# A change to a kernel

A Trainium2 kernel in raw Bass. Each change is traced through the code before it is run; then its result is given, and at the end why.

## The inputs

From the reference program:

~~~python
D_MODEL = 1024
BATCH = 1
SEQ = 512
DEPTH = 2
D_MIX = D_MODEL
D_CONV = D_MIX // 4
D_LRU = D_MIX // 4
D_ATTN = D_MIX // 2
CONV_KERNEL = 31
LRU_HEADS = 4
LRU_HEAD_DIM = D_LRU // LRU_HEADS
LRU_CONV = 4
LRU_C = 8.0
HEAD_DIM = 64
N_Q_HEADS = D_ATTN // HEAD_DIM
N_KV_HEADS = 2
GQA_REP = N_Q_HEADS // N_KV_HEADS
KV_DIM = N_KV_HEADS * HEAD_DIM
WINDOW = 128
BLOCK = 128
REL_BUCKETS = 32
REL_MAX_DIST = 128
D_FF = 2816
ALPHA = (2.0 * DEPTH) ** 0.25
BETA = (8.0 * DEPTH) ** -0.25
LN_EPS = 1e-5
D_IN = 2 * D_CONV + 2 * D_LRU + D_ATTN + 2 * KV_DIM
DEPTH_2 = 1
CTX_LEN = 256
GRID_W = 64
CHUNK = 128
ROWS_PER_CHUNK = CHUNK // GRID_W
EPS = 1e-6
SSD_HEAD_DIM = 64
SSD_HEADS = D_MODEL // SSD_HEAD_DIM
SSD_WIDTH = SSD_HEADS * SSD_HEAD_DIM
SSD_GROUPS = 4
SSD_STATE = 128
SSD_CONV = 3
DT_MIN = 0.001
DT_MAX = 0.1
GN = SSD_GROUPS * SSD_STATE
N_XBC = SSD_WIDTH + 2 * GN
N_SCAN = N_XBC + 2 * SSD_HEADS
MLP_WIDTH = D_MODEL
MLP_GROUP_DIM = 128
N_EXPERTS = 16
def setup_inputs(seed=0):
    out = dict(first_inputs(seed))
    for name, value in second_inputs(seed + 1).items():
        if name != "x":
            out[name + "_2"] = value
    return out
def setup_inputs(seed=0):
    import zlib
    import numpy as np
    out = dict(_drawn_inputs(seed))
    spreads = {}
    factors = {'lru_bx': 8.0, 'attn_sinks': 6.59, 'c_ctx_2': 2.76, 'd_skip_2': 8.0}
    for name, (base, spread) in spreads.items():
        noise = np.random.default_rng([zlib.crc32(name.encode()), seed]).standard_normal(out[name].shape)
        drawn = base * np.exp(spread * noise) if base else spread * noise
        out[name] = __import__('jax').numpy.asarray(drawn.astype(out[name].dtype))
    for name, factor in factors.items():
        out[name] = (out[name] * factor).astype(out[name].dtype)
    return out
~~~

## The kernel

This version passes the check below. Parts that the changes do not touch are left out, as marked.

~~~python
import concourse.bass as bass
from concourse import mybir
from contextlib import ExitStack
import numpy as np
def first_block_program(nc, d, mem):
    f32 = mybir.dt.float32
    ALU, ACT, AX = mybir.AluOpType, mybir.ActivationFunctionType, mybir.AxisListType
    ALPHA = (2.0 * 2) ** 0.25
    L, KT, FT, T = 2, 8, 22, 512
    HEADS, WIN = 8, 128
    SLOTS, HT, HK = 4, T // 2, FT // 2
    ctx = ExitStack()
    with ctx:
        arena, psum, scratch = mem["arena"], mem["psum"], mem["scratch"]
        cursor = [0]
        def place(*shape):
            size = int(np.prod(shape))
# ... lines 18 to 20 left out
            if len(shape) == 2:
                return v.rearrange("p (a b) -> p a b", b=shape[1])
            if len(shape) == 3:
                return v.rearrange("p (a b c) -> p a b c", b=shape[1], c=shape[2])
            return v
        def sem(name):
            return mem["sem"](name)
# ... lines 28 to 39 left out
        params = place(L * CL)
        cur = place(CL)
        lam_y, lam_z, lam_q, lam_s = place(L, 2), place(L, 2), place(L, 2), place(L, 2)
        sinks = place(L * HEADS)
        gate_w = place(4, 128)
        band = place(HEADS, 2 * WIN)
        acc = place(T)
        junk = place(1)
        dsq, vstd, rstd = place(128), place(128), place(128)
        eps_ln, eps_conv = place(1), place(1)
        silu_c = place(2, KT)
        ada_slot = place(KT, 128)
        ada_prod = place(2, KT, 128)
        ada_acc = place(2, 128)
        ones_col = place(1)
        mx, nmx, esink, esum, rsum = (place(2, HEADS) for _ in range(5))
        hid_at = cursor[0]
        hid = place(7, HK, HT)
        blocks = [place(5, HT) for _ in range(2)]
        end = cursor[0]
        cursor[0] = hid_at
        sg = place(2, T)
        gelu_b = place(2, T)
        qT = place(4, T)
        kT = place(T)
        v_tok = place(4, 128)
        r_gate, i_gate, decay, mult = (place(2, T) for _ in range(4))
        conv = place(2, T)
        conv_sq = place(2, T)
        conv_rstd = place(T)
        yT = place(KT, T)
        prob = [place(HEADS, 2 * WIN) for _ in range(2)]
        probT = place(HEADS, 2, WIN)
        cursor[0] = max(cursor[0], end)
        x_tok = yT.rearrange("p a b -> p (a b)").rearrange("p (t n) -> p t n", n=KT * 128)
        rows = prob[0].rearrange("p a b -> p (a b)")[:, 0:768].rearrange("p (a b) -> p a b", b=128)
        onehot = prob[1].rearrange("p a b -> p (a b)")[:, 0:WIN]
        relb = prob[1].rearrange("p a b -> p (a b)")[:, WIN:WIN + HEADS]
        erow = place(3 * WIN)
        r_flat = rT.rearrange("p a b -> p (a b)")
        x_sum = r_flat.rearrange("p (c k h t) -> p c k h t", c=2, k=4, h=2)
        cpad = r_flat[:, 0:2 * (30 + T)].rearrange("p (a b) -> p a b", a=2)
        lpad = r_flat[:, 1084:1084 + 2 * (3 + T)].rearrange("p (a b) -> p a b", a=2)
        xc = r_flat[:, 2114:2114 + 2 * T].rearrange("p (a b) -> p a b", a=2)
        def bank(b):
            return psum[:, b, :]
        def w_blocks(slot, n):
            return ring[slot][:, 0:n * 512].rearrange("p (d k f c) -> p d k f c", d=2, f=2, c=128)
        def w_sums(side, n):
            return wsum[side][:, 0:n * 384].rearrange("p (s k c) -> p s k c", s=3, c=128)
        T1, B11, T3, B21, B22, T2, T4 = range(7)
        LNG, LNB, CB, CG, CBB, LW, LB, BA, BX, LAM, CW, C8, NC8 = (
            0, 24, 48, 50, 52, 54, 62, 64, 66, 68, 70, 132, 134)
        def col(c):
            return cur[:, c:c + 1]
        x_in, rows_in, oh_in, sink_in, e_out, band_in = map(sem, (
            "x_in", "rows_in", "oh_in", "sink_in", "e_out", "band_in"))
        consts, x_tr, par_tr, par_ok, e_mm, e_ok, y_exp, y_in, lam_ok = map(sem, (
            "consts", "x_tr", "par_tr", "par_ok", "e_mm", "e_ok", "y_exp", "y_in", "lam_ok"))
        ada_in, ada_prods, ada_ready, silu_ok, par2_ok = map(sem, (
            "ada_in", "ada_prods", "ada_ready", "silu_ok", "par2_ok"))
        w_ready = [sem(f"w_ready{i}") for i in range(SLOTS)]
        bank_free = [sem("bank_free0"), sem("bank_free1")]
        set_free = [sem("set_free0"), sem("set_free1")]
        unit_done, x_ready, silu_done = sem("unit_done"), sem("x_ready"), sem("silu_done")
        sums_ready, xs_ready, hid_ready, first_ready, r_ready = map(sem, (
            "sums_ready", "xs_ready", "hid_ready", "first_ready", "r_ready"))
        cur_ready = sem("cur_ready")
        acc_ready, centre_done, diff_ready, sq_ready, delta_done, delta_sq, var_done, small_var, std_ready = map(
            sem, ("acc_ready", "centre_done", "diff_ready", "sq_ready", "delta_done", "delta_sq",
                  "var_done", "small_var", "std_ready"))
        rstd_small, rstd_done, norm_ready = map(sem, ("rstd_small", "rstd_done", "norm_ready"))
        gw_ready, gw_used, xc_ready, gate_mm, gates_ready, decay_ready, m2_ready, mult_ready = map(
            sem, ("gw_ready", "gw_used", "xc_ready", "gate_mm", "gates_ready", "decay_ready",
                  "m2_ready", "mult_ready"))
        conv_ready, cmean_done, cdiff, csq, cvar_done, cstd, cnorm, y_act, y_dve = map(sem, (
            "conv_ready", "cmean_done", "cdiff", "csq", "cvar_done", "cstd", "cnorm", "y_act",
            "y_dve"))
        s_done, s_used, max_ready, exp_ready, prob_ready, tr_done, pt_ready, o_done, o_used = map(
            sem, ("s_done", "s_used", "max_ready", "exp_ready", "prob_ready", "tr_done",
                  "pt_ready", "o_done", "o_used"))
        UP, OUT = HK, 14
        PARTS = ((0, 3), (3, 3), (6, 3), (9, 2))
        DOWN = 4 * len(PARTS)
        FFN_U, MIX_U = 2 * UP + DOWN, OUT + KT
        LAYER_U = 2 * FFN_U + MIX_U
        def ffn_at(f):
            return f // 2 * LAYER_U + f % 2 * (FFN_U + MIX_U)
        def mix_at(l):
            return l * LAYER_U + FFN_U
        def loads_of(g):
            return 3 if g % LAYER_U in range(FFN_U + OUT, FFN_U + MIX_U) else 2
        def landed(g):
            return 16 * sum(loads_of(h) for h in range(g % SLOTS, g + 1, SLOTS))
        NORM_ORDER = (0, 4, 1, 5, 2, 6, 3, 7)
        NORM_AT = (0, 4, 0, 4, 4, 0)
        def set_at(f, m):
            return 4 * ((m + (f == 2)) % 2)
        MIX = [("a", 0), ("g", 0), ("a", 1), ("g", 1), ("xb", 0), ("xb", 1), ("gb", 0), ("gb", 1),
               ("k", 0), ("v", 0), ("q", 0), ("q", 1), ("q", 2), ("q", 3)]
        COLS = {"a": 0, "g": 256, "xb": 512, "gb": 768, "k": 1536, "v": 1664}
        block = ctx.enter_context(nc.Block())
        @block.sync
        def _(sp):
            sp.dma_start(x_tok, d["x"][0].rearrange("(t p) n -> p t n", p=128)).then_inc(x_in, 16)
            def tiles(w):
                return w.rearrange("(k p) c -> p k c", p=128)
            def ada_load(a):
                sp.wait_ge(ada_prods, a + 1)
                sp.dma_start(ada_slot, tiles(d["ada_w_2"][0, :, bass.ds(a * 128, 128)])).then_inc(ada_in, 16)
            def up_load(l, s, name, i, g, slot, waits):
                if waits:
                    sp.wait_ge(unit_done, g - SLOTS + 1)
                to = w_blocks(slot, 4).rearrange("p d k f c -> p (d k) f c")
                for half in range(2):
                    cols = bass.ds((i + half * UP) * 128, 128)
                    sp.dma_start(to[:, :, half, :], tiles(d[name][l, s, :, cols])).then_inc(w_ready[slot], 16)
            def first_loads():
# ... lines 158 to 171 stand in the diff
                def pair(i, g, slot, waits):
                    ada_load(i + f * 12)
                    up_load(l, s, "ffn_w_gate", i, g, slot % SLOTS, waits)
                    up_load(l, s, "ffn_w_up", i, g + 1, (slot + 1) % SLOTS, waits)
                if f == 0:
                    first_loads()
                else:
                    pair(0, at, at, True)
                    pair(1, at + 2, at + 2, True)
                with sp.Fori(1, UP // 2) as i:
                    for p in range(2):
                        pair(i * 2 + p, i * 4 + (at + 2 * p), at + 2 * p, True)
                if f == 0:
                    sp.wait_ge(e_out, 16)
                    sp.dma_start(band, bass.AP(scratch.tensor, scratch.offset + WIN - 1,
                                               [[3 * WIN - 1, 128], [128 * 3 * WIN, HEADS], [1, 2 * WIN]]))\
                      .then_inc(band_in, 16)
                pair(UP - 1, at + 2 * UP - 2, at + 2 * UP - 2, True)
                ada_load(f * 12 + UP)
                for u in range(DOWN):
                    g = at + 2 * UP + u
                    q, (k0, n) = u // 4, PARTS[u % 4]
                    sp.wait_ge(unit_done, g - SLOTS + 1)
                    to = w_blocks(g % SLOTS, n).rearrange("p d k f c -> p d k (f c)")
                    for half in range(2):
                        r = (half * HK + k0) * 128
                        sp.dma_start(to[:, half, :, :],
                                     tiles(d["ffn_w_down"][l, s, r:r + n * 128, q * 256:q * 256 + 256]))\
                          .then_inc(w_ready[g % SLOTS], 16)
            for l in range(L):
                ffn_loads(2 * l)
                if l:
                    sp.wait_ge(gw_used, l)
                sp.wait_ge(consts, 1)
                for a, name in enumerate(("lru_wa", "lru_wx")):
                    for half in range(2):
                        part = slice(64 * half, 64 * half + 64)
                        src = d[name][l].rearrange("(t f) i j -> f i t j", f=2)[half]
                        sp.dma_start(gate_w[part, 2 * a:2 * a + 2, part], src).then_inc(gw_ready, 16)
                for n, (kind, t) in enumerate(MIX):
                    g = mix_at(l) + n
                    slot = g % SLOTS
                    sp.wait_ge(unit_done, g - SLOTS + 1)
                    to = ring[slot][:, 0:KT * 128].rearrange("p (k c) -> p k c", c=128)
                    if kind == "q":
                        for h in range(2):
                            c = 1024 + 64 * (t + 4 * h)
                            sp.dma_start(to[:, :, 64 * h:64 * h + 64], tiles(d["w_in"][l, :, c:c + 64]))\
                              .then_inc(w_ready[slot], 16)
                    else:
                        c = COLS[kind] + 128 * t
                        for h in range(2):
                            sp.dma_start(to[:, 4 * h:4 * h + 4, :],
                                         tiles(d["w_in"][l, 512 * h:512 * h + 512, c:c + 128]))\
                              .then_inc(w_ready[slot], 16)
                for i in range(KT):
                    g = mix_at(l) + OUT + i
                    slot = g % SLOTS
                    sp.wait_ge(unit_done, g - SLOTS + 1)
                    to = ring[slot][:, 0:KT * 128].rearrange("p (k c) -> p k c", c=128)
                    cols = slice(i * 128, i * 128 + 128)
                    sp.dma_start(to[:, 0:4, :], tiles(d["w_out"][l, 0:512, cols])).then_inc(w_ready[slot], 16)
                    for h in range(2):
                        src = d["w_out"][l, 512 + 256 * h:768 + 256 * h, cols]
                        sp.dma_start(to[64 * h:64 * h + 64, 4:8, :],
                                     src.rearrange("(j p) c -> p j c", p=64)).then_inc(w_ready[slot], 16)
                ffn_loads(2 * l + 1)
        @block.gpsimd
        def _(pool):
            pool.memset(gate_w, 0.0)
            pool.memset(onesD, 1.0 / 1024)
            pool.memset(ones256, 1.0 / 256)
            pool.memset(ones768, 1.0 / 768)
            pool.memset(eps_ln, 1e-5 / ALPHA ** 2)
            pool.memset(row_of, 0.0)
            pool.memset(eps_conv, 1e-5)
            pool.memset(ones_col, 1.0)
            pool.memset(ada_acc, 0.0)
            pool.memset(ident, 0.0)
            pool.drain()
            for g in range(4):
                pool.memset(row_of[32 * g:32 * g + 1, g, :], 1.0)
            pool.drain()
            pool.affine_select(out=ident, in_=ident, compare_op=ALU.not_equal, fill=1.0, base=0,
# ... lines 256 to 261 stand in the diff
                pool.wait_ge(ada_in, a * 16 + 16)
                pool.wait_ge(ada_ready, a + 1)
                for w in range(2):
                    last = pool.tensor_tensor(ada_prod[:, w, :, :], ada_slot,
                                              silu_c[:, w, :].unsqueeze(2).to_broadcast([128, KT, 128]),
                                              ALU.mult)
                last.then_inc(ada_prods, 1)
            def sum_tiles(l, n):
                for i in range(3):
                    if n == 1:
                        pool.wait_ge(bank_free[0], l * 11 + 7 + i + 1)
                        pool.wait_ge(bank_free[1], l * 11 + 7 + i + 1)
                    else:
                        pool.wait_ge(r_ready, l * 8 + n // 2 * 4 + i + 1)
                    if i == 0:
                        pool.tensor_tensor(acc, rT[:, 0, :], rT[:, 1, :], ALU.add)
                    else:
                        for k in (2 * i, 2 * i + 1):
                            pool.drain()
                            last = pool.tensor_tensor(acc, acc, rT[:, k, :], ALU.add)
                last.then_inc(acc_ready, 1)
            for l in range(L):
                for n in range(3):
                    if n != 1:
                        with pool.Fori(0, UP + 1) as i:
                            ada_products(i + (2 * l + n // 2) * 12)
                    sum_tiles(l, n)
        @block.tensor
        def _(pe):
            pe.sem_inc(set_free[0], 1)
            pe.wait_ge(consts, 1)
            pe.wait_ge(x_in, 16)
            for j, k in enumerate(NORM_ORDER):
                if j >= 2:
                    pe.wait_ge(x_ready, j - 1)
                for t in range(4):
                    mm = pe.transpose(bank(6 + j % 2)[:, t * 128:(t + 1) * 128],
                                      x_tok[:, t, k * 128:(k + 1) * 128], ident)
                mm.then_inc(x_tr, 1)
            pe.wait_ge(rows_in, 16 * (11 * L + 9))
            for l in range(L):
                pe.transpose(psum[:, 4, l * 132:l * 132 + 70], rows[0:70, 2 * l, :], ident[0:70, 0:70])
                mm = pe.transpose(psum[:, 4, l * 132 + 70:l * 132 + 132], rows[0:62, 2 * l + 1, :],
                                  ident[0:62, 0:62])
            pe.transpose(psum[:, 4, 264:376], rows[0:112, 4, :], ident[0:112, 0:112])
            mm = pe.transpose(psum[:, 4, 376:424], rows[0:48, 5, :], ident[0:48, 0:48])
            mm.then_inc(par_tr, 1)
            pe.wait_ge(oh_in, 32)
            pe.matmul(psum[0:HEADS, 5, 0:WIN], relb[0:32, :], onehot[0:32, :], start=True, stop=True)\
              .then_inc(e_mm, 1)
            def norm_centre(n):
                pe.wait_ge(acc_ready, n + 1)
                pe.matmul(bank(NORM_AT[n]), ones768, acc, start=True, stop=True).then_inc(centre_done, 1)
            def norm_stats(n):
                at = NORM_AT[n]
                def small(b, tile, start, stop):
                    for g in range(4):
                        mm = pe.matmul(psum[32 * g:32 * g + 32, at + b, 0:128], onesD[:, 0:32],
                                       tile[:, g * 128:g * 128 + 128], start=start, stop=stop)
                    return mm
                for k in range(6):
                    if k % 2 == 0:
                        pe.wait_ge(sq_ready, n * 5 + k // 2 + 1)
                    small(2, xT[:, k, :], k == 0, False)
                pe.wait_ge(diff_ready, n * 4 + 4)
                pe.matmul(bank(at + 1), onesD, rT[:, 6, :], start=True, stop=False)
                pe.matmul(bank(at + 1), onesD, rT[:, 7, :], start=False, stop=True).then_inc(delta_done, 1)
                small(3, rT[:, 6, :], True, False)
                small(3, rT[:, 7, :], False, True).then_inc(delta_done, 1)
                for k in (6, 7):
                    pe.wait_ge(sq_ready, n * 5 + k - 2)
                    mm = small(2, xT[:, k, :], False, k == 7)
                mm.then_inc(var_done, 1)
                pe.wait_ge(rstd_small, n + 1)
                for g in range(4):
                    mm = pe.matmul(psum[:, at + 3, g * 128:g * 128 + 128], row_of[:, g, :], rstd,
                                   start=True, stop=True)
                mm.then_inc(rstd_done, 1)
            def ada_column(a, b0):
                pe.wait_ge(ada_ready, a + 2)
                for w in range(2):
                    pe.matmul(psum[:, b0 + 3, HT + w:HT + w + 1], ada_acc[:, w, :], ones_col,
                              start=False, stop=True, skip_group_check=True)
            def products(b0, wv, sv, k, right, first, last):
                left = ((0, 0, wv[:, 0, k, 0, :], B11), (0, HT, wv[:, 1, k, 0, :], B21),
                        (3, 0, sv[:, 2, k, :], B22), (1, 0, sv[:, 1, k, :], T2),
                        (1, HT, wv[:, 1, k, 1, :], T4), (2, 0, sv[:, 0, k, :], T1),
                        (2, HT, wv[:, 0, k, 1, :], T3))
                for b, c, w, x in left:
                    mm = pe.matmul(psum[:, b0 + b, c:c + HT], w, right(x), start=(first and c == 0),
                                   stop=last, skip_group_check=True)
                return mm
            def up_unit(f, m, slot, k_waits, column):
# ... lines 355 to 396 left out
            def scores(l, n):
# ... lines 398 to 401 left out
                first = 0 if n else WIN
# ... lines 403 to 445 left out
                            if kind == "v":
                                mm = pe.matmul(bank(side)[:, t * 128:(t + 1) * 128],
                                               xT[:, k, t * 128:(t + 1) * 128], w[:, k, :],
                                               start=(j == 0), stop=(j == KT - 1))
                            else:
                                mm = pe.matmul(bank(side), w[:, k, :], xT[:, k, :],
                                               start=(j == 0), stop=(j == KT - 1))
                    mm.then_inc(unit_done, 1)
                pe.wait_ge(xc_ready, l + 1)
                pe.wait_ge(gw_ready, l * 64 + 64)
                for a in range(2):
                    for t in range(2):
                        mm = pe.matmul(bank(4 + 2 * a + t), gate_w[:, 2 * a + t, :], xc[:, t, :],
                                       start=True, stop=True)
                mm.then_inc(gate_mm, 1)
                pe.wait_ge(conv_ready, l + 1)
                for t in range(2):
                    mm = pe.matmul(bank(2), ones256, conv[:, t, :], start=(t == 0), stop=(t == 1))
                mm.then_inc(cmean_done, 1)
                for t in range(2):
                    pe.wait_ge(csq, l * 2 + t + 1)
                    mm = pe.matmul(bank(3), ones256, conv_sq[:, t, :], start=(t == 0), stop=(t == 1))
                mm.then_inc(cvar_done, 1)
                pe.wait_ge(bank_free[0], l * 11 + 7)
                pe.wait_ge(bank_free[1], l * 11 + 7)
                pe.wait_ge(cstd, l + 1)
                scores(l, 0)
                for n in range(4):
                    if n < 3:
                        scores(l, n + 1)
                    attend(l, n)
                pe.sem_inc(gw_used, 1)
                for i in range(KT):
                    side, g = i % 2, mix_at(l) + OUT + i
                    pe.wait_ge(w_ready[g % SLOTS], landed(g))
                    pe.wait_ge(bank_free[side], l * 11 + 7 + i // 2)
                    if i == KT - 1:
                        norm_centre(l * 3 + 1)
                    if i == 0:
                        pe.wait_ge(o_used, l * 4 + 4)
                        pe.wait_ge(y_act, l * 2 + 2)
                        pe.wait_ge(y_dve, l * 2 + 2)
                    for k in range(KT):
                        mm = pe.matmul(bank(side), ring[g % SLOTS][:, k * 128:(k + 1) * 128],
                                       yT[:, k, :], start=(k == 0), stop=(k == KT - 1))
                    mm.then_inc(unit_done, 1)
                norm_stats(l * 3 + 1)
            for l in range(L):
                ffn(2 * l)
                mixer(l)
# ... lines 496 to 502 stand in the diff
                                 d[name][l].rearrange("s (k p) -> (s k) p", p=128)).then_inc(rows_in, 16)
                    at += 24
                for name in ("conv_dw_b", "conv_ln_g", "conv_ln_b", "lru_conv_w", "lru_conv_b",
                             "lru_ba", "lru_bx", "lru_lambda"):
                    n = 8 if name == "lru_conv_w" else 2
                    src = (d[name][l].rearrange("s (k p) -> (s k) p", p=128) if n == 8
                           else d[name][l].rearrange("(k p) -> k p", p=128))
                    act.dma_start(rows[at:at + n, 2 * l, :], src).then_inc(rows_in, 16)
# ... lines 511 to 524 stand in the diff
            act.wait_ge(par2_ok, 1)
            act.activation(silu_c.rearrange("p w k -> p (w k)"), params2[:, 0:16], ACT.Silu)\
# ... lines 527 to 532 stand in the diff
                    act.wait_ge(diff_ready, n * 4 + p + 1)
                    act.activation(xT[:, 2 * p:2 * p + 2, :], rT[:, 2 * p:2 * p + 2, :], ACT.Square)\
                       .then_inc(sq_ready, 1)
            def norm(n, g):
                act.wait_ge(diff_ready, n * 4 + 4)
                for k in (6, 7):
                    act.activation(xT[:, k, :], rT[:, k, :], ACT.Square).then_inc(sq_ready, 1)
                act.wait_ge(delta_done, n * 2 + 2)
                act.activation(dsq, psum[:, NORM_AT[n] + 3, 0:128], ACT.Square).then_inc(delta_sq, 1)
                act.wait_ge(small_var, n + 1)
                act.activation(vstd, vstd, ACT.Sqrt, bias=eps_ln).then_inc(std_ready, 1)
                for j, k in enumerate(NORM_ORDER):
                    act.wait_ge(norm_ready, n * KT + j + 1)
                    act.activation(xT[:, k, :], rT[:, k, :], ACT.Identity, bias=col(LNB + g + k),
                                   scale=col(LNG + g + k)).then_inc(x_ready, 1)
            def ffn(f):
                at = ffn_at(f)
                def first_product(m, g, b0):
                    act.wait_ge(unit_done, g + 1)
                    act.copy(blocks[m][:, 4, :], psum[:, b0, 0:HT]).then_inc(first_ready, 1)
                def pair(i, g):
                    first_product(0, g, set_at(f, 0))
                    act.wait_ge(set_free[0], i + (f * 13 + 2))
                    act.activation(blocks[0][:, 0:4, :], blocks[0][:, 0:4, :], ACT.Silu).then_inc(silu_done, 1)
                    first_product(1, g + 1, set_at(f, 1))
                with act.Fori(0, UP) as i:
                    pair(i, i * 2 + at)
                n = f // 2 * 3 + f % 2 * 2
                act.activation(junk, eps_ln, ACT.Sqrt)
                for q in range(4):
                    if q == 3:
                        early_squares(n)
                    first_product(q % 2, at + 2 * UP + 4 * q + 3, set_at(f, q % 2))
                norm(n, f % 2 * 16)
            def exps(l, n):
                act.wait_ge(max_ready, l * 4 + n + 1)
                first = 0 if n else WIN
                for h in range(HEADS):
                    p = prob[n % 2][:, h, first:]
                    act.activation(p, p, ACT.Exp, bias=nmx[:, n % 2, h:h + 1],
                                   accum_out=esum[:, n % 2, h:h + 1])
                act.activation(esink[:, n % 2, :], esink[:, n % 2, :], ACT.Exp).then_inc(exp_ready, 1)
            def copies(l, n):
                for r in range(4):
                    act.wait_ge(tr_done, l * 16 + n * 4 + r + 1)
                    first = 0 if n else 1
                    src = psum[:, 2 + r % 2, :].rearrange("p (h f q) -> p h f q", f=2, q=128)
                    act.copy(probT[:, 2 * r:2 * r + 2, first:, :], src[:, :, first:, :])\
                       .then_inc(pt_ready, 1)
                act.wait_ge(o_done, l * 4 + n + 1)
                act.copy(yT[:, 4:8, n * 128:(n + 1) * 128],
                         psum[:, n % 2, :].rearrange("p (j q) -> p j q", q=128)).then_inc(o_used, 1)
            def mixer(l):
# ... lines 586 to 619 left out
                for t in range(2):
                    act.wait_ge(cnorm, l * 2 + t + 1)
                    act.activation(yT[:, t, :], conv[:, t, :], ACT.Silu, bias=col(CBB + t))\
# ... lines 623 to 628 left out
                act.activation(junk, eps_ln, ACT.Sqrt)
                early_squares(l * 3 + 1)
                norm(l * 3 + 1, 8)
            for l in range(L):
# ... lines 633 to 637 left out
        def _(dve):
# ... lines 639 to 647 left out
            def early_diffs(n):
                dve.drain()
                dve.wait_ge(centre_done, n + 1)
                centre = bank(NORM_AT[n]).unsqueeze(1).to_broadcast([128, 2, T])
# ... lines 652 to 654 left out
            def norm(n, f):
                centre = bank(NORM_AT[n]).unsqueeze(1).to_broadcast([128, 2, T])
# ... lines 657 to 660 left out
                of_delta = bank(NORM_AT[n] + 1).unsqueeze(1).to_broadcast([128, 2, T])
# ... lines 662 to 683 left out
            def put_modulation(a, b):
                dve.tensor_tensor(mod[:, bass.ds(a + 1, 1), :].rearrange("p a b -> p (a b)"),
                                  psum[:, b, HT:HT + 2],
                                  params2[:, bass.ds(a + 16, 1)].to_broadcast([128, 2]), ALU.add)
# ... lines 688 to 706 left out
            def collect(m, ready, b0):
# ... lines 708 to 710 left out
                dve.tensor_tensor(out[:, 0:5:4, :], out[:, 4:5, :].to_broadcast([128, 2, HT]), ps[:, 1:3, :],
                                  ALU.add)
                dve.drain()
                dve.tensor_tensor(out[:, 1:4:2, :], out[:, 4:5, :].to_broadcast([128, 2, HT]), ps[:, 4:6, :],
# ... lines 715 to 717 left out
                dve.tensor_tensor(out[:, 2:4, :], out[:, 3:4, :].to_broadcast([128, 2, HT]), ps[:, 3:5, :],
# ... lines 719 to 775 left out
            def scores(l, n):
                b, first = n % 2, 0 if n else WIN
# ... lines 778 to 788 left out
            def normalise(l, n):
                b, first = n % 2, 0 if n else WIN
# ... lines 791 to 796 left out
                dve.tensor_tensor(p, p, rsum[:, b, :].unsqueeze(2).to_broadcast([128, HEADS, 256 - first]),
                                  ALU.mult).then_inc(prob_ready, 1)
            def taps(out, pad, n, w, bias):
                for c in range(n):
                    for t in range(2):
                        src = pad[:, t, c:c + T]
                        if c == 0:
                            last = dve.tensor_scalar(out[:, t, :], src, col(w + t), col(bias + t),
                                                     ALU.mult, ALU.add)
                        else:
                            last = dve.scalar_tensor_tensor(out=out[:, t, :], in0=src,
# ... lines 808 to 813 left out
            def mixer(l):
                if l == 0:
                    dve.wait_ge(sink_in, 16)
                    dve.wait_ge(band_in, 16)
                sink_of[0] = sinks[:, l * HEADS:(l + 1) * HEADS]
# ... lines 819 to 874 left out
            dve.memset(erow[0:HEADS, :], -1e30)
# ... lines 876 to 885 left out
            dve.tensor_copy(erow[0:HEADS, WIN:2 * WIN], psum[0:HEADS, 5, 0:WIN]).then_inc(e_ok, 1)
# ... lines 887 to 915 left out
            dve.wait_ge(consts, 1)
            dve.drain()
            dve.sem_inc(ada_ready, 1)
            for l in range(L):
# ... lines 920 to 924 left out
def second_mixer_program(nc, d, mem):
    f32 = mybir.dt.float32
    ALU, ACT, AX = mybir.AluOpType, mybir.ActivationFunctionType, mybir.AxisListType
    KT, T, C = 8, 512, 256
# ... lines 929 to 933 left out
    with ctx:
        arena, psum = mem["arena"], mem["psum"]
        cursor = [0]
        def place(*shape):
            size = int(np.prod(shape))
# ... lines 939 to 941 left out
            if len(shape) == 2:
                return v.rearrange("p (a b) -> p a b", b=shape[1])
            if len(shape) == 3:
                return v.rearrange("p (a b c) -> p a b c", b=shape[1], c=shape[2])
            return v
        def sem(name):
            return mem["sem"]("m_" + name)
# ... lines 949 to 979 left out
        before = arena[:, scan_at:scan_at + 4096]
# ... lines 981 to 991 left out
        ln_w, ln_b, bs_bc = tail[:, 0:1024], tail[:, 1024:2048], tail[:, 2048:3072]
# ... lines 993 to 1006 left out
        names = ("ctx_in small_in wdt_in ones_ok consts ctx_tr ctx_t a_exp "
# ... lines 1008 to 1013 left out
        s = {n: sem(n) for n in names}
        w_ready = [sem("w_ready0"), sem("w_ready1")]
        bank_free = [sem("bank_free0"), sem("bank_free1")]
# ... lines 1017 to 1020 left out
        def _(sp):
# ... lines 1022 to 1039 left out
            sp.dma_start(d_all, d["d_skip_2"][0].partition_broadcast(128)).then_inc(s["small_in"], 16)
            sp.dma_start(dt_bias, d["dt_bias_2"][0].rearrange("a h -> (a h)").partition_broadcast(128))\
              .then_inc(s["small_in"], 16)
            sp.dma_start(a_neg, d["a_log_2"][0].rearrange("a h -> (a h)").partition_broadcast(128))\
# ... lines 1044 to 1060 left out
            for to, name in ((ln_w, "sgu_ln_w_2"), (ln_b, "sgu_ln_b_2")):
                sp.dma_start(to, d[name][0].partition_broadcast(128)).then_inc(s["ln_in"], 16)
            sp.dma_start(bs_bc, d["b_s_2"][0].rearrange("g i -> (g i)").partition_broadcast(128))\
# ... lines 1064 to 1076 left out
        def _(pool):
# ... lines 1078 to 1096 left out
            pool.sem_inc(s["consts"], 1)
            for n in range(NT * G):
                c, g, b = n // G, n % G, n % 2
                ct = xbc[:, CM + g, c * CH:(c + 1) * CH].unsqueeze(1).to_broadcast([128, 4, CH])
# ... lines 1101 to 1104 left out
                dtb = dt[:, c, H + 4 * g:H + 4 * g + 4].unsqueeze(2).to_broadcast([128, 4, CH])
# ... lines 1106 to 1111 left out
        def _(pe):
# ... lines 1113 to 1191 left out
            pe.wait_ge(s["consts"], 1)
# ... lines 1193 to 1205 left out
            def bcasts(n):
# ... lines 1207 to 1214 left out
                for way, tri in ((0, tri_f), (1, tri_b)):
                    for h in range(4):
                        col = dta[:, c, H * way + 4 * g + h:H * way + 4 * g + h + 1]
                        mm = pe.matmul(psum[:, 2 + 3 * b + way, h * CH:(h + 1) * CH],
                                       col.to_broadcast([128, 128]), tri, start=True, stop=True)
# ... lines 1220 to 1313 left out
        def _(act):
# ... lines 1315 to 1330 left out
            def scan_units(pair0, n, pad, width, dst, tile0=0):
                with act.Fori(0, n) as i:
# ... lines 1333 to 1335 left out
                    for side in range(2):
                        act.wait_ge(s["conv_done"], (i + (pair0 - CTX)) * 2 + side + 1)
                        act.activation(dst[:, bass.ds(i * 2 + (tile0 + side), 1), :].rearrange("p a b -> p (a b)"),
                                       cv[:, side, 0:width], ACT.Silu,
# ... lines 1340 to 1420 left out
            for n in range(8):
# ... lines 1422 to 1424 left out
                act.activation(z_s[:, n % 2, :], bank(n % 2), ACT.Silu).then_inc(bank_free[n % 2], 1)
# ... lines 1426 to 1437 left out
        def _(dve):
            for k in range(KT):
                dve.tensor_tensor(sq_l[:, k, :], res[:, k, :], res[:, k, :], ALU.mult).then_inc(s["sql_ready"], 1)
            n1 = params[:, PN1:PN1 + KT].unsqueeze(2).to_broadcast([128, KT, 2])
# ... lines 1442 to 1449 left out
            for src, dst, r, which, n_ready in ((c_in, xm_c, rstd_c, 1, s["nc_ready"]),
                                                (res, xm, rstd, 0, s["nl_ready"])):
                for k in range(KT):
                    dve.scalar_tensor_tensor(out=dst[:, k, :], in0=src[:, k, :],
# ... lines 1454 to 1461 left out
            def time_steps(call, t0, n):
                x, e, z, q, p = (v[:, t0:t0 + n, :] for v in (dt, dt_y, dt_z, dt_q, dt_s))
                bias = dt_bias.unsqueeze(1).to_broadcast([128, n, 32])
# ... lines 1465 to 1489 left out
                dve.tensor_tensor(dta[:, t0:t0 + n, :], x, a_neg.unsqueeze(1).to_broadcast([128, n, 32]),
# ... lines 1491 to 1517 left out
            def weigh(k):
# ... lines 1519 to 1521 left out
                w = w_end[:, t, H * way:H * way + H].unsqueeze(2).to_broadcast([128, H, 64])
                dve.tensor_tensor(heads(xw[:, k % 2, :]), heads(x_tok[:, t % NT, :]), w, ALU.mult)\
                   .then_inc(s["xw_ready"], 1)
            def pass_state(k):
                way, t, a, b = all_steps[k]
                old, new = state[way][:, a, :], state[way][:, b, :]
                dec = c_dec[:, t, H * way:H * way + H].unsqueeze(2).to_broadcast([128, H, 64])
# ... lines 1529 to 1540 left out
            dve.wait_ge(s["consts"], 1)
# ... lines 1542 to 1559 left out
            def masked(n):
# ... lines 1561 to 1564 left out
                for m, at, mask in ((df, 2 + 3 * b, mask_f), (db, 3 + 3 * b, mask_b)):
                    last = dve.tensor_tensor(m[:, b, :, :], psum[:, at, :].rearrange("p (h i) -> p h i", i=CH),
                                             mask.unsqueeze(1).to_broadcast([128, 4, CH]), ALU.add)
                last.then_inc(s["tm_ready"], 1)
            def combine(n):
# ... lines 1570 to 1572 left out
                dve.tensor_tensor(m, m, dt[:, c, 4 * g:4 * g + 4].unsqueeze(2).to_broadcast([128, 4, CH]),
# ... lines 1574 to 1578 left out
                dve.tensor_tensor(m, m, psum[:, 4 + 3 * b, 0:CH].unsqueeze(1).to_broadcast([128, 4, CH]),
# ... lines 1580 to 1610 left out
            def gate_u(g):
                dve.wait_ge(s["mix_done"], g + 1)
                bias = bs_bc[:, g * CH:(g + 1) * CH].unsqueeze(1).to_broadcast([128, NT, CH])
# ... lines 1614 to 1638 left out
            dve.tensor_tensor(v_tok, v_tok, ln_b.unsqueeze(1).to_broadcast([128, NT, 1024]), ALU.add)\
# ... lines 1640 to 1667 left out
def experts_program(nc, d, mem):
    f32 = mybir.dt.float32
    ALU, ACT, AX = mybir.AluOpType, mybir.ActivationFunctionType, mybir.AxisListType
    KT, T, NT, E, CAP, D = 8, 512, 4, 16, 64, 1024
    PAIRS, SLOTS = E // 2, 12
    ctx = ExitStack()
    with ctx:
        arena, psum = mem["arena"], mem["psum"]
        cursor = [0]
        def place(*shape):
            size = int(np.prod(shape))
# ... lines 1679 to 1681 left out
            if len(shape) == 2:
                return v.rearrange("p (a b) -> p a b", b=shape[1])
            if len(shape) == 3:
                return v.rearrange("p (a b c) -> p a b c", b=shape[1], c=shape[2])
# ... lines 1686 to 1716 left out
        junk = hid[:, 0:T]
# ... lines 1718 to 1726 left out
        s = {n: mem["sem"]("e_" + n) for n in (
            "consts const_in ws_ready sq_act sq_dve router_in lt_done lg_ok rstd_ok fstd_tr var_done std_ready n_ready xf_ready logit_done aff_sub aff_exp "
# ... lines 1729 to 1731 left out
        w_ready = [mem["sem"](f"e_w_ready{i}") for i in range(SLOTS)]
        block = ctx.enter_context(nc.Block())
        @block.sync
        def _(sp):
            sp.dma_start(w_router, d["router_w_2"][0].rearrange("(k p) e -> p k e", p=128))\
              .then_inc(s["router_in"], 16)
            sp.dma_start(slot_iota, d["slot_iota"].partition_broadcast(128)).then_inc(s["const_in"], 16)
            sp.dma_start(slot_of_part, d["slot_of_partition"]).then_inc(s["const_in"], 16)
            sp.dma_start(pair_rows, d["pair_selector"]).then_inc(s["const_in"], 16)
            sp.dma_start(final_w, d["final_norm_w_2"].partition_broadcast(128)).then_inc(s["const_in"], 16)
            with sp.Fori(0, PAIRS) as q:
                for u in range(3 * KT):
                    name, k = ("w_gate_2", "w_up_2", "w_down_2")[u // KT], u % KT
                    sp.wait_ge(s["unit_used"], q * (3 * KT) + (u + 1))
                    src = d[name][0, bass.ds(q * 2, 2), k * 128:(k + 1) * 128, :]
                    sp.dma_start(ring[u % SLOTS], src.rearrange("e p c -> p e c"))\
# ... lines 1748 to 1753 left out
        def _(pool):
# ... lines 1755 to 1758 left out
            pool.sem_inc(s["consts"], 1)
# ... lines 1760 to 1763 left out
        def _(pe):
            pe.sem_inc(s["unit_used"], SLOTS)
            pe.sem_inc(s["y_free"], 1)
            pe.wait_ge(s["consts"], 1)
# ... lines 1768 to 1889 left out
        def _(act):
            for k in range(0, KT, 2):
                act.activation(squares[:, k, :], res[:, k, :], ACT.Square).then_inc(s["sq_act"], 1)
            act.wait_ge(s["consts"], 1)
# ... lines 1894 to 1909 left out
            def pair(q, first, more):
# ... lines 1911 to 1915 left out
                act.activation(hid, psum[:, 0:2, :].rearrange("p b c -> p (b c)"), ACT.Silu)\
# ... lines 1917 to 1937 left out
        def _(dve):
# ... lines 1939 to 1943 left out
            dve.tensor_tensor(w_scaled, w_router, nscale.unsqueeze(2).to_broadcast([128, KT, E]), ALU.mult)\
# ... lines 1945 to 1961 left out
            dve.tensor_tensor(aff, logits, amax.unsqueeze(2).to_broadcast([128, NT, E]), ALU.subtract)\
# ... lines 1963 to 1968 left out
            dve.tensor_tensor(aff, aff, asum.unsqueeze(2).to_broadcast([128, NT, E]), ALU.mult)\
# ... lines 1970 to 1981 left out
            dve.wait_ge(s["consts"], 1)
# ... lines 1983 to 1991 left out
            for e0, e1 in ((0, 2), (2, E)):
                for t in range(NT):
                    last = dve.tensor_tensor(one_hot[:, t, e0 * CAP:e1 * CAP].rearrange("p (e c) -> p e c", c=CAP),
                                             slot_iota.unsqueeze(1).to_broadcast([128, e1 - e0, CAP]),
                                             slot_tok[:, t, e0:e1].unsqueeze(2).to_broadcast([128, e1 - e0, CAP]),
# ... lines 1997 to 2007 left out
            def pair(q, first, more):
# ... lines 2009 to 2022 left out
                dve.scalar_tensor_tensor(out=junk, in0=psum[:, 3, :], scalar=1.0, in1=scatter,
# ... lines 2024 to 2041 left out
_INS = ("x rel_bias ln_g ln_b ffn_w_gate ffn_w_up ffn_w_down w_in conv_dw_w conv_dw_b conv_ln_g conv_ln_b "
        "lru_conv_w lru_conv_b lru_wa lru_ba lru_wx lru_bx lru_lambda attn_sinks w_out c_2 ctx_2 c_ctx_2 "
        "ada_w_2 ada_b_2 norm1_w_2 norm2_w_2 w_in_2 conv_w_2 conv_b_2 dt_bias_2 a_log_2 d_skip_2 "
        "ssd_norm_w_2 sgu_ln_w_2 sgu_ln_b_2 w_s_2 b_s_2 w_pa_2 w_pb_2 w_o_2 router_w_2 w_gate_2 w_up_2 "
        "w_down_2 final_norm_w_2").split()
def shape_constants():
# ... lines 2048 to 2050 left out
    onehot = (np.arange(32)[:, None] == bucket[None, :]).astype(np.float32)
    part = np.arange(128)
    selector = (np.arange(16)[:, None, None] == 2 * np.arange(8)[None, :, None] + part // 64)
    return {"bucket_onehot": onehot, "slot_iota": np.arange(64, dtype=np.float32),
            "slot_of_partition": (part % 64).astype(np.float32)[:, None],
            "pair_selector": selector.astype(np.float32)}
def build(nc, d):
    f32 = mybir.dt.float32
    size = 53000
    scratch = nc.dram_tensor("band_scratch", (8, 128, 384), f32, kind="Internal").ap()
    d["res_scratch"] = nc.dram_tensor("residual_scratch", (128, 8, 512), f32, kind="Internal").ap()
    with ExitStack() as ctx:
        mem = {"arena": ctx.enter_context(nc.sbuf_tensor("arena", [128, size], f32)),
               "psum": ctx.enter_context(nc.psum_tensor("psum", [128, 8, 512], f32)),
               "scratch": scratch, "size": size}
        for program in (first_block_program, second_mixer_program, experts_program):
            sems = []
            def sem(name):
                sems.append(nc.alloc_semaphore(name))
                return sems[-1]
            mem["sem"] = sem
# ... lines 2072 to 2074 left out
def kernel(**inputs):
# ... lines 2076 to 2079 left out
    for name, a in [(n, inputs[n]) for n in _INS] + list(shape_constants().items()):
        a = np.ascontiguousarray(a)
        arrays[f"in_{name}_dram"] = a
        d[name] = nc.dram_tensor(f"in_{name}_dram", a.shape, mybir.dt.from_np(a.dtype),
# ... lines 2084 to 2088 left out
~~~

## The check

Each version is built for the chip and then run in the instruction-level simulator with its race detector on. The run must end, and the outputs must be finite and agree with the reference within bounds. A version can fail by a data race, a semaphore race, a deadlock, NaN or inf, wrong values, a read of memory that it has not written, or a refusal by the build. The simulator fills memory that was never written with NaN and refuses most reads of bytes that still belong to an earlier tile. The race detector takes semaphore waits and drains, with what follows from them, as order. Queue order serves between TensorE's matmuls and transposes, except in the row-tile case below; on another engine it does not order a compute instruction's write after an earlier compute instruction's read, whatever the distance. It also counts as data races, when nothing orders them, two engines on one PSUM bank and 32-partition quadrant, reads included; two matmuls from different row tiles of one tiling mode into one bank and quadrant; and two Pool instructions in which different Q7 cores both read or both write the same 16 partitions, the cores being counted from each operand's start partition. A wait on an engine's compute instruction covers its earlier compute instructions. Most reads of SBUF or PSUM bytes last written under another tensor's name are refused, padding included.

## Change 1, to the kernel above

~~~diff
--- before.py
+++ after.py
@@ -158,14 +158,8 @@
                 for i in range(2):
                     up_load(0, 0, "ffn_w_gate", i, 2 * i, 2 * i, False)
                     up_load(0, 0, "ffn_w_up", i, 2 * i + 1, 2 * i + 1, False)
-                sp.dma_start(onehot[0:32, :], d["bucket_onehot"]).then_inc(oh_in, 16)
-                sp.dma_start(relb[0:32, :], d["rel_bias"]).then_inc(oh_in, 16)
-                ada_load(0)
-                sp.dma_start(sinks, d["attn_sinks"].rearrange("l h -> (l h)").partition_broadcast(128))\
-                  .then_inc(sink_in, 16)
-                sp.wait_ge(e_ok, 1)
-                sp.dma_start(scratch, erow[0:HEADS, :].unsqueeze(1).to_broadcast([HEADS, 128, 3 * WIN]))\
-                  .then_inc(e_out, 16)
+                    if i == 0:
+                        ada_load(0)
                 ada_load(1)
             def ffn_loads(f):
                 l, s, at = f // 2, f % 2, ffn_at(f)
@@ -256,6 +250,29 @@
                                pattern=[[-1, 128]], channel_multiplier=1)
             pool.drain()
             pool.sem_inc(consts, 1)
+            for l in range(1, L):
+                at = 0
+                for name in ("ln_g", "ln_b"):
+                    pool.dma_start(rows[at:at + 24, 2 * l, :],
+                                 d[name][l].rearrange("s (k p) -> (s k) p", p=128)).then_inc(rows_in, 16)
+                    at += 24
+                for name in ("conv_dw_b", "conv_ln_g", "conv_ln_b", "lru_conv_w", "lru_conv_b",
+                             "lru_ba", "lru_bx", "lru_lambda"):
+                    n = 8 if name == "lru_conv_w" else 2
+                    src = (d[name][l].rearrange("s (k p) -> (s k) p", p=128) if n == 8
+                           else d[name][l].rearrange("(k p) -> k p", p=128))
+                    pool.dma_start(rows[at:at + n, 2 * l, :], src).then_inc(rows_in, 16)
+                    at += n
+                pool.dma_start(rows[0:62, 2 * l + 1, :],
+                             d["conv_dw_w"][l].rearrange("s (k p) -> (s k) p", p=128)).then_inc(rows_in, 16)
+            at = 0
+            for name, n in (("c_2", 8), ("c_ctx_2", 8), ("ada_b_2", 48), ("norm1_w_2", 8), ("norm2_w_2", 8),
+                            ("conv_b_2", 16), ("ssd_norm_w_2", 8), ("final_norm_w_2", 8)):
+                v = d[name] if len(d[name].shape) == 1 else d[name][0]
+                pool.dma_start(rows[at:at + n, 4, :], v.rearrange("(k p) -> k p", p=128)).then_inc(rows_in, 16)
+                at += n
+            pool.dma_start(rows[0:48, 5, :], d["conv_w_2"][0].rearrange("s (k p) -> (s k) p", p=128))\
+              .then_inc(rows_in, 16)
             pool.sem_inc(ada_prods, 1)
             pool.wait_ge(silu_ok, 1)
             def ada_products(a):
@@ -496,7 +513,12 @@
                 ffn(2 * l + 1)
         @block.scalar
         def _(act):
-            for l in range(L):
+            act.activation(junk, eps_ln, ACT.Silu)
+            act.dma_start(onehot[0:32, :], d["bucket_onehot"]).then_inc(oh_in, 16)
+            act.dma_start(relb[0:32, :], d["rel_bias"]).then_inc(oh_in, 16)
+            act.dma_start(sinks, d["attn_sinks"].rearrange("l h -> (l h)").partition_broadcast(128))\
+              .then_inc(sink_in, 16)
+            for l in range(1):
                 at = 0
                 for name in ("ln_g", "ln_b"):
                     act.dma_start(rows[at:at + 24, 2 * l, :],
@@ -511,14 +533,6 @@
                     at += n
                 act.dma_start(rows[0:62, 2 * l + 1, :],
                              d["conv_dw_w"][l].rearrange("s (k p) -> (s k) p", p=128)).then_inc(rows_in, 16)
-            at = 0
-            for name, n in (("c_2", 8), ("c_ctx_2", 8), ("ada_b_2", 48), ("norm1_w_2", 8), ("norm2_w_2", 8),
-                            ("conv_b_2", 16), ("ssd_norm_w_2", 8), ("final_norm_w_2", 8)):
-                v = d[name] if len(d[name].shape) == 1 else d[name][0]
-                act.dma_start(rows[at:at + n, 4, :], v.rearrange("(k p) -> k p", p=128)).then_inc(rows_in, 16)
-                at += n
-            act.dma_start(rows[0:48, 5, :], d["conv_w_2"][0].rearrange("s (k p) -> (s k) p", p=128))\
-              .then_inc(rows_in, 16)
             for j, k in enumerate(NORM_ORDER):
                 act.wait_ge(x_tr, j + 1)
                 act.copy(xT[:, k, :], bank(6 + j % 2)).then_inc(x_ready, 1)
@@ -527,6 +541,9 @@
                .then_inc(silu_ok, 1)
             act.wait_ge(y_in, 1)
             act.activation(lam_y, lam_y, ACT.Exp).then_inc(y_exp, 1)
+            act.wait_ge(e_ok, 1)
+            act.dma_start(scratch, erow[0:HEADS, :].unsqueeze(1).to_broadcast([HEADS, 128, 3 * WIN]))\
+               .then_inc(e_out, 16)
             act.wait_ge(consts, 1)
             def early_squares(n):
                 for p in range(3):
~~~

### Trace

1. Hunks in diff order.
 - Sync, `first_loads`: the `onehot`, `relb` and `sinks` loads, the `e_ok` wait and the `scratch` store leave. `ada_load(0)` moves between the i = 0 and i = 1 weight loads. Touches `oh_in`, `sink_in`, `e_ok`, `e_out`, `ada_in`, `w_ready[0..3]`.
 - Pool: after `pool.sem_inc(consts, 1)`, DMAs for l = 1 into `rows[.., 2, :]` and `rows[0:62, 3, :]`, then the second program's parameters into `rows[.., 4, :]` and `rows[0:48, 5, :]`, all on `rows_in`.
 - Scalar, start: new `act.activation(junk, eps_ln, ACT.Silu)`, the three small loads, and the parameter loop cut to `range(1)`.
 - Scalar: the `rows` 4 and 5 loads leave.
 - Scalar, after `y_exp`: `wait_ge(e_ok, 1)` and the `scratch` store with `e_out`.

2. Sync hunk. `ada_load(0)` starts with `sp.wait_ge(ada_prods, a + 1)`, so it needs `ada_prods` >= 1. That comes from `pool.sem_inc(ada_prods, 1)`, which now follows Pool's DMAs. Pool waits on nothing before it, so SP goes on. The i = 1 loads fill slots 2 and 3, after slots 0 and 1 as before. `ada_load(1)` needs `ada_prods` >= 2, which is product 0. Product 0 needs `silu_ok`, `ada_in` >= 16 and `ada_ready` >= 1. `silu_ok` comes from ACT after `par2_ok`, a chain that needs `rows_in`, `x_in` and `consts`. Of these three, only `x_in` comes from SP, by its first DMA. Can SP block the `e_out` chain? SP no longer waits for `e_ok` or issues the store; it meets the chain's end at `sp.wait_ge(e_out, 16)`, inside `f == 0` after the Fori. No cycle here.

3. `ada_in` arithmetic: load 0 gives 16 and load 1 gives 32. Pool waits for `a * 16 + 16`, and load a + 1 is issued only after product a. No two loads share the semaphore in flight. The placement among the weight loads does not alter these counts.

4. Count of `rows_in`. PE waits for `16 * (11 * L + 9)` = 16 × 31 = 496. ACT with l = 0: 2 + 8 + 1 = 11 DMAs. Pool with l = 1: 11, plus 8 for `c_2` to `final_norm_w_2`, plus 1 for `conv_w_2`, making 20. The total is 31 DMAs, 496. Two queues add to one semaphore, but the only printed wait is for the full sum, so no partial count can stand in for a particular DMA.

5. Rows addressed. For l = 1, `at` runs 0, 24, 48, 50, 52, 54, 62, 64, 66, 68 and ends at 70, matching `rows[0:70, 2 * l, :]`. Row 4: 8 + 8 + 48 + 8 + 8 + 16 + 8 + 8 = 112, matching `rows[0:112, 4, :]`. The two engines write different middle indices (0, 1 against 2 to 5), so the destinations are disjoint. The source and destination dtypes show no cast, and a plain SWDGE copy is legal on Pool.

6. Do Pool's DMAs collide with Pool's own memsets? `rows` is a view of `prob[0]`; the printed memset targets are constants placed outside it. The drain and `pool.sem_inc(consts, 1)` come before these DMAs, so `consts` is not delayed.

7. Moved small loads. `oh_in` gets 16 + 16 = 32, and PE waits `oh_in` >= 32 before reading `relb[0:32]` and `onehot[0:32]`. `onehot` is columns 0:128 of `prob[1]` and `relb` is 128:136, which are disjoint. `sinks` is read by DVE after `dve.wait_ge(sink_in, 16)`. Each keeps its semaphore.

8. Overlay question: can DVE write `hid` over `onehot` before the matmul has read it? `hid` starts at `hid_at` with 7 × 11 × 256 = 19712 columns. `prob[1]` lies at 15872 + 2048 = 17920 to 19968 above `hid_at`, so they do overlap. DVE's copy of `psum[0:HEADS, 5, 0:WIN]` into `erow` precedes its layer loop, and that result exists only after the matmul. The wait on `e_mm` is in left-out lines that the diff does not touch. `erow` is placed after `end`, outside `hid`.

9. Moved `scratch` store. ACT waits `e_ok` >= 1, given by DVE's copy into `erow`. Could DVE need ACT beyond this point before giving `e_ok`? ACT has already given the eight `x_ready`, `silu_ok` and `y_exp`. The rest of DVE's startup is left out, but the printed ACT signals it could use at this stage are out. The earlier memset of `erow` is on DVE, and any drain between lies in untouched lines. SP loads `band` only after `e_out` >= 16, the full count, so the DRAM write has landed before the read.

10. New first ACT instruction: `act.activation(junk, eps_ln, ACT.Silu)`. It reads `eps_ln`, a one-column slice of the arena, and writes `junk`. Who writes `eps_ln`? `pool.memset(eps_ln, 1e-5 / ALPHA ** 2)` on Pool, fifth in its stream. Which wait on ACT comes before the read? None: it is the first statement of `@block.scalar`. The first printed ACT wait is `act.wait_ge(x_tr, j + 1)`, and `act.wait_ge(consts, 1)` comes later still. Pool has no wait on ACT before the memset either, so nothing orders the pair in either direction. The architecture page of the Trainium skill says that engines run in parallel and meet only through semaphores.

11. What value does it meet? Pool first fills `gate_w` (4 × 128 = 512 elements), then the `onesD`, `ones256` and `ones768` memsets, then `eps_ln`. ACT starts at once, but a Silu table load of roughly 1.3 µs may stand before the ACTIVATE, as the Trainium skill's ScalarE page gives for `ACT_TABLE_LOAD`. Pool's fills take time of the same order. So the read may find unwritten NaN bytes or the finished constant, depending on timing. The missing order holds under either timing.

12. Does the result matter? `junk` is not read by any printed line of this program, so a NaN there would not spread to an output. The later Sqrt uses of `eps_ln` follow `act.wait_ge(consts, 1)` and are ordered. Only the new early read lacks an edge. The two accesses touch identical bytes, a Pool write and an ACT read, and queue order cannot help across engines.

13. Weighing. The semaphore counts, the row layout and the moved DMAs all close. The new Silu warm-up is an unordered read against Pool's memset of `eps_ln`. That data race exists on every schedule. A read of never-written bytes is possible only if ACT gets there ahead of Pool, so it ranks second, with a NaN in `junk` behind it. The forecast is a data race on `eps_ln`.

Verdict before the run: it fails with a data race (chance of passing: 4 in 100).

### Result

The version failed with a data race.

~~~text
RaceCondition: Single-core race (core 0)
WRITE(arena) without proper synchronization with prior op READ(arena) which is Activation instruction #1, but this WRITE is only synchronized with Activation instructions through #0.
Prior Instruction I-4491 : ACT Activation out=[dt.float32@arena_set+24250:[[53000, 128], [1, 1]]] in=[dt.float32@arena_set+24635:[[53000, 128], [1, 1]], 0, 1, 0] func=ActivationFunctionType.Silu 
Current Instruction I-802 :  PL Memset out=[dt.float32@arena_set+24635:[[53000, 128], [1, 1]]] mode=Const constant=916964780 
~~~

## Trying a fix

Step 10 found it. The READ is ACT's `act.activation(junk, eps_ln, ACT.Silu)`, with `eps_ln` at 24635 and `junk` at 24250; the WRITE is Pool's memset, whose constant 916964780 encodes 5e-6. The repair needs `consts` before the read, placed after ACT's loads so none is delayed.

~~~diff
--- before.py
+++ after.py
@@ -514,5 +514,4 @@
         @block.scalar
         def _(act):
-            act.activation(junk, eps_ln, ACT.Silu)
             act.dma_start(onehot[0:32, :], d["bucket_onehot"]).then_inc(oh_in, 16)
             act.dma_start(relb[0:32, :], d["rel_bias"]).then_inc(oh_in, 16)
@@ -534,4 +533,6 @@
                 act.dma_start(rows[0:62, 2 * l + 1, :],
                              d["conv_dw_w"][l].rearrange("s (k p) -> (s k) p", p=128)).then_inc(rows_in, 16)
+            act.wait_ge(consts, 1)
+            act.activation(junk, eps_ln, ACT.Silu)
             for j, k in enumerate(NORM_ORDER):
                 act.wait_ge(x_tr, j + 1)
~~~

Pool drains its memsets before `pool.sem_inc(consts, 1)`, so the moved Silu reads a finished `eps_ln`. Pool waits for nothing before that increment, and PE needs `consts` before the first `x_tr` anyway, so no cycle arises. No semaphore total or space changes. The remaining risk is a fault in the moved DMAs that this race hid, likely small because their counts and destinations close; left-out DVE lines keep some doubt. Chance of passing: 88 in 100.

The patched version stopped with an error in the simulator.

~~~text
RuntimeError: Attempt to update semaphore #101 rows_in in software dma but it must start at 0 and instead its value is 32
~~~

### A second try, on top of the first

The race on `eps_ln` is gone, and the error that now shows lies in the change's moved parameter loads, which the trace had accepted by their total. The message says that a software DMA wants `rows_in` to start at 0 but meets 32. ACT's `rows` loads add 16 each to it, so 32 are already there when Pool's first load is set up. The Trainium skill's DMA page asks for a dedicated semaphore that is 0 at first DMA use. The line that set it off is Pool's `pool.dma_start(rows[at:at + 24, 2 * l, :]`, with the other four Pool sites alike. A repair has to give Pool its own semaphore and split PE's wait: ACT's 11 loads make 176, and Pool's 11 + 8 + 1 = 20 make 320. Moving the loads back to ACT would undo the change.

~~~diff
--- before.py
+++ after.py
@@ -99,4 +99,5 @@
         ada_in, ada_prods, ada_ready, silu_ok, par2_ok = map(sem, (
             "ada_in", "ada_prods", "ada_ready", "silu_ok", "par2_ok"))
+        rows2_in = sem("rows2_in")
         w_ready = [sem(f"w_ready{i}") for i in range(SLOTS)]
         bank_free = [sem("bank_free0"), sem("bank_free1")]
@@ -255,5 +256,5 @@
                 for name in ("ln_g", "ln_b"):
                     pool.dma_start(rows[at:at + 24, 2 * l, :],
-                                 d[name][l].rearrange("s (k p) -> (s k) p", p=128)).then_inc(rows_in, 16)
+                                 d[name][l].rearrange("s (k p) -> (s k) p", p=128)).then_inc(rows2_in, 16)
                     at += 24
                 for name in ("conv_dw_b", "conv_ln_g", "conv_ln_b", "lru_conv_w", "lru_conv_b",
@@ -262,16 +263,16 @@
                     src = (d[name][l].rearrange("s (k p) -> (s k) p", p=128) if n == 8
                            else d[name][l].rearrange("(k p) -> k p", p=128))
-                    pool.dma_start(rows[at:at + n, 2 * l, :], src).then_inc(rows_in, 16)
+                    pool.dma_start(rows[at:at + n, 2 * l, :], src).then_inc(rows2_in, 16)
                     at += n
                 pool.dma_start(rows[0:62, 2 * l + 1, :],
-                             d["conv_dw_w"][l].rearrange("s (k p) -> (s k) p", p=128)).then_inc(rows_in, 16)
+                             d["conv_dw_w"][l].rearrange("s (k p) -> (s k) p", p=128)).then_inc(rows2_in, 16)
             at = 0
             for name, n in (("c_2", 8), ("c_ctx_2", 8), ("ada_b_2", 48), ("norm1_w_2", 8), ("norm2_w_2", 8),
                             ("conv_b_2", 16), ("ssd_norm_w_2", 8), ("final_norm_w_2", 8)):
                 v = d[name] if len(d[name].shape) == 1 else d[name][0]
-                pool.dma_start(rows[at:at + n, 4, :], v.rearrange("(k p) -> k p", p=128)).then_inc(rows_in, 16)
+                pool.dma_start(rows[at:at + n, 4, :], v.rearrange("(k p) -> k p", p=128)).then_inc(rows2_in, 16)
                 at += n
             pool.dma_start(rows[0:48, 5, :], d["conv_w_2"][0].rearrange("s (k p) -> (s k) p", p=128))\
-              .then_inc(rows_in, 16)
+              .then_inc(rows2_in, 16)
             pool.sem_inc(ada_prods, 1)
             pool.wait_ge(silu_ok, 1)
@@ -316,5 +317,6 @@
                                       x_tok[:, t, k * 128:(k + 1) * 128], ident)
                 mm.then_inc(x_tr, 1)
-            pe.wait_ge(rows_in, 16 * (11 * L + 9))
+            pe.wait_ge(rows_in, 16 * 11)
+            pe.wait_ge(rows2_in, 16 * (11 * (L - 1) + 9))
             for l in range(L):
                 pe.transpose(psum[:, 4, l * 132:l * 132 + 70], rows[0:70, 2 * l, :], ident[0:70, 0:70])
~~~

Pool's software DMAs now meet a semaphore that nothing else increments, and PE waits for both full sums, 176 and 320, before the transposes. No wait is added on Pool or ACT, so no cycle arises. One more semaphore is needed, and the left-out lines that handle the `sems` list likely cover it. A left-out wait on `rows_in`, or a further fault in the software DMAs, would be the remaining risk. Chance of passing: 84 in 100.

The patched version passed the check.

The run confirms both parts together: the Silu behind `consts`, and `rows2_in` for Pool's 20 software DMAs with PE's waits split. The first try's run no longer reported the race, but it stopped at the other error, so only the passing run shows that the race is gone. The patched version was not run on a chip. The patch cures both faults and keeps the moved loads; it gives up only the warm-up's place at the head of ACT. The warm-up, with its wait in front, could also stand between the three small loads and the parameter loop.

## Why change 1 failed

The deciding rule is that engines run in parallel and synchronise only through semaphores. The message applies it to a write after a read. In the passing kernel, the printed ACT reads of `eps_ln` stood behind `act.wait_ge(consts, 1)`, which Pool releases only past the memset and its drains.

The runs showed a second fault, which the race had hidden. A software DMA's completion semaphore must be 0 at its first use. Before the change, the printed `rows_in` loads were all ACT's, which are hardware DMAs, and the simulator had let them share the semaphore. PE's wait for the full sum orders its reads of `rows`, but it does not make the starting value 0.

On a chip the order would be just as missing, but no printed line reads `junk` as input and the read cannot damage the memset, so likely only the checker objects (not run).

The trace in hindsight. The forecast was right. Step 10 decided it: it names the Pool writer, the ACT reader and the missing wait in both directions. Step 11 left open which access comes first; the message shows that the read did in this run, and the check reported the race, not a read of unwritten memory. Step 4 closed the sharing of `rows_in` by ACT and Pool DMAs from its single full-count wait. The sum is right, but the step did not ask what value Pool's first software DMA would meet, and step 13 counted the moved DMAs as closed. The first try's run showed that the shared semaphore is refused, and the patched version passed with a separate one. Steps 6, 8 and 9 rested partly on left-out placements and DVE lines.

To carry over. When a warm-up activation is added at the head of an engine's stream, find who writes its input and whether a wait stands before it, even if its output is thrown away. When DMAs move to Pool, check also that their semaphore is still 0 at its first use there, and not only that its total adds up.
